# Six-phase trunk of feed-forward and mixer blocks with adaptive normalisation

A Trainium2 kernel in Tile, and a series of changes to it. Each change is traced through the code, then its result is given.

The activations stay in SBUF as eight [128, 512] fp32 tiles xs, and six phases (feed-forward or mixer) update them in turn. Each fp32 operand of the large products is split into a high and a low F32R half, and mm3 issues three matmuls per 128-deep block into a PSUM bank from the six slots of tag mm. Weights pass through the tags raw (4 slots) and wh and wl (8 slots each), while background jobs in bg load modulation weights and prepare weights for later phases at run_bg calls. Each phase ends with a tail over two column halves, during which the next phase's head weights are brought in and the chain generators apply the norms. Tile supplies the semaphores and the slots; inside manual_schedule blocks the named engines keep the order of the code.

## The inputs

The reference program's inputs, by name, type and shape:

~~~text
x: float32 [1, 512, 1024]
c: float32 [1, 1024]
ada_w: float32 [2, 1024, 9216]
ada_b: float32 [2, 9216]
norm_pre: float32 [2, 3, 1024]
norm_post: float32 [2, 3, 1024]
ffn_w13: float32 [2, 2, 1024, 5632]
ffn_w2: float32 [2, 2, 2816, 1024]
ab_w_in: float32 [1, 1024, 2048]
a_conv_w: float32 [1, 4, 512]
a_conv_b: float32 [1, 512]
a_gate_w: float32 [1, 8, 64, 128]
a_gate_b: float32 [1, 8, 128]
a_lam: float32 [1, 512]
b_conv_w: float32 [1, 31, 512]
b_conv_b: float32 [1, 512]
b_norm_g: float32 [1, 512]
b_norm_b: float32 [1, 512]
ab_w_out: float32 [1, 1024, 1024]
c_w_in: float32 [1, 1024, 2048]
c_b_in: float32 [1, 2048]
c_norm_g: float32 [1, 1024]
c_norm_b: float32 [1, 1024]
c_w_s: float32 [1, 8, 128, 128]
c_b_s: float32 [1, 8, 128]
c_w_out: float32 [1, 1024, 1024]
~~~

## The kernel

This version passes the check below. Parts that the changes do not touch are left out, as marked.

~~~python
from contextlib import ExitStack
import concourse.bass as bass
import concourse.tile as tile
from concourse import mybir
from concourse._compat import with_exitstack
F32 = mybir.dt.float32
F32R = mybir.dt.float32r
I32 = mybir.dt.int32
AF = mybir.ActivationFunctionType
ALU = mybir.AluOpType
ADD, SUB, MUL, MAX, MIN = ALU.add, ALU.subtract, ALU.mult, ALU.max, ALU.min
P = 128
D = 1024
T = 512
KT = D // P
CHUNKS = ((0, 7), (7, 14), (14, 22))
NPAIR = 22
EPS = 1e-6
NTAIL, MTAIL = 7, 7
NPART = 2
TMP, TMPH, CP = 4, 6, 2
NPE, NPOOL = 8, 11
ORDER = "v t0 g x0 t1 x1 s0 t2 x2 s1 t3 x3 s2 a0 s3 a1 a2 a3"
MANS = "PAVG"
AHEAD = 2
W_POOL, W_TAP = 1.404, 0.9
W_N = (0.5, 4.0, 0.2, 1.2, 0.3, 2.0, 0.3)
W_S = (5.02, 32.4)
GSQ = {2, 3}
HLAG = 2
HOLD = 1
LATE, LATE_Y = 3, 1
W_0, W_A, W_ST, W_BC, W_UP, W_SQ, W_H = 1.606, 0.51, 1.903, 0.459, 0.81, 2.2, 0.868
W_SQ1 = 0.8
WARM = (3, 8, 7, 10)
SPREAD = (1, 3)
NGRP = 7
LATEBG = 5
SKIP = 4
GEND = (0, 2, 4)
RS_K, RS_M, RS_LAM = 1595932672.0, 0.7968772241196176, 1.7184540125001495
RS_B = (-0.909977446949489, 0.8672014441568064, -0.9214060018510342, 1.468497630945705)
HALVES = ((0, 256), (256, 512))
MODS = {0: ((1, (1, 0, 2)), (2, (1, 0))), 2: ((2, (2,)), (3, (1, 0, 2))), 3: ((4, (1, 0, 2)), (5, (1, 0))), 5: ((5, (2,)),)}
KEEP = {0: (1, 2), 2: (3,), 3: (4, 5)}
def merge(*lists):
    return [x for _, _, x in sorted(((i + 0.5) / len(v), n, x) for n, v in enumerate(lists) for i, x in enumerate(v))]
_VEC = [
# ... lines 49 to 51 left out
_OFF = {}
# ... lines 53 to 56 left out
NVEC = _n
@with_exitstack
def trunk_kernel(ctx: ExitStack, tc: tile.TileContext, a: dict, out: bass.AP):
    nc = tc.nc
    V, S, PE, G = nc.vector, nc.scalar, nc.tensor, nc.gpsimd
    cst = ctx.enter_context(tc.tile_pool(name="cst", bufs=1))
    sb = ctx.enter_context(tc.tile_pool(name="sb", bufs=1))
    ps = ctx.enter_context(tc.tile_pool(name="ps", bufs=1, space=bass.MemoryType.PSUM))
    dram = ctx.enter_context(tc.tile_pool(name="dram", bufs=1, space=bass.MemoryType.DRAM))
    uid = [0]
    def nm(base):
        uid[0] += 1
        return f"{base}_{uid[0]}"
    def t_tmp(w=T):
        if w == 256:
            return sb.tile([P, w], F32, tag="tmph", bufs=TMPH, name=nm("tmph"))
        return sb.tile([P, w], F32, tag="tmp", bufs=TMP, name=nm("tmp"))
    def t_small(w):
        return sb.tile([P, w], F32, tag=f"small{w}", bufs=6, name=nm("sm"))
    def t_hid(dt=F32):
        return sb.tile([P, T], dt, tag="hid", bufs=16, name=nm("hid"))
    def t_y():
        return sb.tile([P, T], F32, tag="y", bufs=8, name=nm("y"))
    def t_raw():
        return sb.tile([P, 1024], F32, tag="raw", bufs=4, name=nm("raw"))
    def t_mm(shape=(P, T)):
        return ps.tile(list(shape), F32, tag="mm", bufs=6, name=nm("mm"))
    def t_st():
        return ps.tile([P, T], F32, tag="st", bufs=2, name=nm("st"))
    xs = [cst.tile([P, T], F32, name=f"x{f}") for f in range(KT)]
    crow = t_raw()
    nc.sync.dma_start(crow[0:1, :], a["c"])
    for f in range(KT):
        nc.sync.dma_start(xs[f], a["x"][f])
    vec = cst.tile([P, NVEC], F32, name="vec")
    def vc(name, i=0, w=None):
        o, n = _OFF[name]
        return vec[:, o + i : o + i + (n - i if w is None else w)]
    ones = cst.tile([P, P], F32, name="ones")
    V.memset(ones, 1.0)
    ident = cst.tile([P, P], F32, name="ident")
    G.affine_select(
        out=ident, in_=ones, pattern=[[-1, P]], compare_op=ALU.is_equal, fill=0.0, base=0, channel_multiplier=1
    )
    cb = cst.tile([P, D], F32, name="cb")
    modc = cst.tile([P, 144], F32, name="modc")
    drv = cst.tile([P, 144], F32, name="drv")
    def dcol(ph, typ, f, w=1):
        o = ph * 24 + typ * 8 + f
        return drv[:, o : o + w]
    def ada_block(ph, typ, f, w=None):
        i = ph * 24 + typ * 8 + f
        w = t_raw() if w is None else w
        nc.sync.dma_start(w, a["ada_w"][i])
        V.scalar_tensor_tensor(w, w, 0.5, cb, op0=MUL, op1=MUL, accum_out=modc[:, i : i + 1])
    def ada_fin(ph, typ, f, w):
        i = ph * 24 + typ * 8 + f
        m = modc[:, i : i + w]
        d = dcol(ph, typ, f, w)
        n = ph * 8 + f
        if w == 1:
            if typ == 0:
                V.tensor_scalar(d, m, vc("ada_b", i, 1), None, op0=ADD)
            else:
                V.tensor_scalar(d, m, b1[:, f : f + 1], vc("pre", n, 1), op0=ADD, op1=MUL)
            return
        if typ == 0:
            V.tensor_tensor(d, m, vc("ada_b", i, w), op=ADD)
            return
        V.tensor_tensor(m, m, vc("ada_b", i, w), op=ADD)
        V.scalar_tensor_tensor(d, m, 1.0, vc("pre" if typ == 1 else "post", n, w), op0=ADD, op1=MUL)
        if typ == 2 and ph % 3 != 1:
            V.tensor_scalar(d, d, 0.5, None, op0=MUL)
    def ada_jobs(ph, typs):
        jobs = []
        for typ in typs:
            for f in range(KT):
                def job(typ=typ, f=f):
                    ada_block(ph, typ, f)
                    if f == KT - 1:
                        ada_fin(ph, typ, 0, KT)
                jobs.append(job)
        return jobs
    bg = []
    fence = [None]
    def set_fence():
        fence[0] = next(i for i in reversed(nc.cur_bb.bb.instructions) if i.engine == nc.vector.engine)
    bgn, later = [0, 0, 0], []
    def set_slots(n, skip=0):
        bgn[:] = [n - skip, len(bg), -skip]
    def run_bg(every=False):
        n, total, i = bgn
        if i < 0:
            bgn[2] += 1
            return
        bgn[2] = i + 1
        stores, later[:] = later[:], []
        for go in stores:
            go()
        k = len(bg) if every else max(0, len(bg) - total * max(0, n - i - 1) // n)
        for _ in range(k):
            if fence[0] is None:
                bg.pop(0)()
            else:
                with tc.issue_after(fence[0]):
                    bg.pop(0)()
        if every:
            for go in later:
                go()
            later.clear()
    class Flow:
        def __init__(self):
            self.t, self.gens, self.busy = 0.0, [], False
        def tick(self, dt):
            self.t += dt
# ... lines 172 to 174 left out
            for g in list(self.gens):
                while g in self.gens and g[0] <= self.t:
                    w = next(g[1], None)
                    if w is None:
                        self.gens.remove(g)
                    else:
                        g[0] = max(g[0], self.t - 0.5) + w
            self.busy = False
        def start(self, gen, delay=0.0):
            self.gens.append([self.t + delay, gen])
# ... lines 185 to 191 left out
        def until(self, g, cond):
            self.busy = True
            while not cond():
                next(g)
            self.busy = False
    flow = Flow()
    def load_w(src, cols, eng=V):
        return split_w(fetch_w(src, cols), cols, eng)
    def fetch_w(src, cols):
        raw = t_raw()
        nc.sync.dma_start(raw[:, :cols], src)
        return raw
    def t_w():
        return (
            sb.tile([P, 1024], F32R, tag="wh", bufs=8, name=nm("wh")),
            sb.tile([P, 1024], F32R, tag="wl", bufs=8, name=nm("wl")),
        )
    def split_w(raw, cols, eng):
        wh, wl = t_w()
        S.activation(wh[:, :cols], raw[:, :cols], AF.Copy)
        eng.tensor_tensor(wl[:, :cols], raw[:, :cols], wh[:, :cols].bitcast(F32), op=SUB)
        return wh, wl
    def split(hi, lo, src, scale=None):
        if scale is None:
            S.activation(hi, src, AF.Copy)
            V.tensor_tensor(lo, src, hi.bitcast(F32), op=SUB)
        else:
            S.activation(hi, src, AF.Copy, scale=scale)
            V.scalar_tensor_tensor(lo, src, scale, hi.bitcast(F32), op0=MUL, op1=SUB)
    def mm3(o, w, c0, hi, lo, start, stop, shared=False):
        wh, wl = w[0][:, c0 : c0 + P], w[1][:, c0 : c0 + P]
        PE.matmul(o, lhsT=wh, rhs=hi, start=start, stop=False, skip_group_check=shared)
        PE.matmul(o, lhsT=wl, rhs=hi, start=False, stop=False, skip_group_check=shared)
        PE.matmul(o, lhsT=wh, rhs=lo, start=False, stop=stop, skip_group_check=shared)
        flow.tick(3 * o.shape[1] / 2400)
    def rsqrt(src, scale):
        w = src.shape[1]
        v, y, q, t = t_small(w), t_small(w), t_small(w), t_small(w)
        V.tensor_scalar(v, src, scale * RS_LAM, EPS * RS_LAM, op0=MUL, op1=ADD)
        V.tensor_scalar(y.bitcast(I32), v.bitcast(I32), -0.5, RS_K, op0=MUL, op1=ADD)
        V.tensor_tensor(q, y, y, op=MUL)
        if w <= 2:
            for i in range(w):
                c = slice(i, i + 1)
                V.tensor_scalar(q[:, c], q[:, c], v[:, c], -RS_M, op0=MUL, op1=ADD)
        else:
            V.tensor_tensor(q, q, v, op=MUL)
            V.tensor_scalar(q, q, -RS_M, None, op0=ADD)
        V.scalar_tensor_tensor(t, q, RS_B[0], q, op0=ADD, op1=MUL)
        V.scalar_tensor_tensor(t, t, RS_B[1], q, op0=ADD, op1=MUL)
        V.scalar_tensor_tensor(t, t, RS_B[2], q, op0=ADD, op1=MUL)
        V.scalar_tensor_tensor(y, t, RS_B[3], y, op0=ADD, op1=MUL)
        return y
    def rms_stat(ssq):
        n = ssq.w // P
        st = t_st()
        parts = [ssq.acc] + [t for t, _ in ssq.queue]
        for k, t in enumerate(parts):
            for i in range(n):
                PE.matmul(
                    st[:, i : i + 1], lhsT=t[:, i * P : (i + 1) * P], rhs=ones[:, 0:1],
                    start=(k == 0 and i == 0), stop=(k == len(parts) - 1), skip_group_check=True,
                )
        return rsqrt(st[:, :n], 1.0 / D)
    def rms_bcast(y):
        n = y.shape[1]
        bc = t_st()
        for i in range(n):
# ... lines 260 to 263 left out
    hh = [cst.tile([P, T], F32R, name=f"hh{f}") for f in range(KT)]
    hl = [cst.tile([P, T], F32R, name=f"hl{f}") for f in range(KT)]
    class SumSq:
        def __init__(self, w, late):
            self.w, self.late = w, late
            self.n = 0
            self.acc = None
            self.queue = []
        def add(self, src):
            self.n += 1
            if self.n == 1:
                t = t_tmp(T) if self.w == T else sb.tile([P, 256], F32, tag="acc", bufs=3, name=nm("acc"))
                self.acc = t
            else:
                t = t_tmp(self.w)
            S.activation(t, src, AF.Square)
            if self.n > KT - self.late:
                self.queue.append((t, lambda: V.tensor_tensor(self.acc, self.acc, t, op=ADD)))
            elif self.n > 1:
                G.tensor_tensor(self.acc, self.acc, t, op=ADD)
        def finish(self):
            while self.queue:
                self.queue.pop(0)[1]()
    def pre_h(ph, f, bc, lo, hi, t):
        V.scalar_tensor_tensor(t, xs[f][:, lo:hi], dcol(ph, 1, f), bc, op0=MUL, op1=MUL)
        S.activation(hh[f][:, lo:hi], t, AF.Identity, bias=dcol(ph, 0, f))
        return lambda: V.scalar_tensor_tensor(
            hl[f][:, lo:hi], t, dcol(ph, 0, f), hh[f][:, lo:hi].bitcast(F32), op0=ADD, op1=SUB
        )
    have, spread_done = {}, set()
    def chain(ph, ys, ssq, lo, hi, last):
        if not (last and lo):
            ssq.finish()
        yield W_A
        y = rms_stat(ssq)
        yield W_ST
        bc = rms_bcast(y)
        yield W_BC
        sq = SumSq(hi - lo, LATE)
        def scaled(f):
            y = ys[f][:, lo:hi]
            V.scalar_tensor_tensor(y, y, dcol(ph, 2, f), bc, op0=MUL, op1=MUL)
        scaled(0)
        for f in range(KT):
            if f < KT - 1:
                scaled(f + 1)
            e = G if last and lo and f in GEND else V
            e.tensor_tensor(xs[f][:, lo:hi], xs[f][:, lo:hi], ys[f][:, lo:hi], op=ADD)
            if last:
                nc.sync.dma_start(out[f * P : (f + 1) * P, lo:hi], xs[f][:, lo:hi])
            else:
                sq.add(xs[f][:, lo:hi])
            yield W_UP
        if last:
            return
        if lo:
            yield W_SQ1
        else:
            sq.finish()
            yield W_SQ
        y = rms_stat(sq)
        yield W_ST
        bc = rms_bcast(y)
        spread_done.add((ph, lo))
        yield W_BC
        low = []
        for f in range(KT):
            low.append(pre_h(ph + 1, f, bc, lo, hi, ys[f][:, lo:hi]))
            if f >= HLAG:
                low.pop(0)()
                have[lo] += 1
            yield W_H
        for go in low:
            go()
            have[lo] += 1
            yield W_H / 2
    class Ready:
        def prepare(self):
            self.kept = {}
            def job(k):
                cols = self.cols
                w = load_w(self.src[k], cols)
                d = [dram.tile([P, cols], F32, tag=nm("kept"), name=nm("kept")) for _ in range(2)]
                self.kept[k] = d
                def store():
                    for i in range(2):
                        nc.sync.dma_start(d[i], w[i].bitcast(F32)[:, :cols])
                later.append(store)
            return [lambda k=k: job(k) for k in range(KT)]
        def bring(self, k):
            self.w[k] = t_w()
            for i in range(2):
                nc.sync.dma_start(self.w[k][i].bitcast(F32)[:, : self.cols], self.kept[k][i])
    class PairHead(Ready):
        def __init__(self, src, evac, n=3):
            self.src, self.evac_pair, self.n = src, evac, n
            self.cols = 2 * n * P
            self.w, self.raw = {}, {}
            self.banks = {}
        def fetch(self, k):
            self.raw[k] = fetch_w(self.src[k], 2 * self.n * P)
        def split(self, k, eng):
            self.w[k] = split_w(self.raw.pop(k), 2 * self.n * P, eng)
        def alloc(self, lo, hi):
            if hi - lo == T:
                prs = [(t_mm(), t_mm()) for _ in range(3)] + [(t_st(), t_st())]
                self.banks[lo] = [(g[:, :], u[:, :]) for g, u in prs]
                return False
            prs = [t_mm((P, 2, 256)) for _ in range(3)]
            self.banks[lo] = [(t[:, 0, :], t[:, 1, :]) for t in prs]
            return True
        def mm_start(self, k):
            ops = [(b, (2 * p + s) * P) for p in range(self.n) for s, b in enumerate(self.banks[0][p])]
            order = [(0, hh[k]), (0, hl[k]), (1, hh[k])]
            for i, (part, h) in enumerate(order):
                for b, c in ops:
                    PE.matmul(
                        b, lhsT=self.w[k][part][:, c : c + P], rhs=h, start=(k == 0 and i == 0),
                        stop=(k == KT - 1 and i == 2),
                    )
        def mm_last(self, k):
# ... lines 385 to 398 left out
        def mm(self, lo, hi):
            shared = self.alloc(lo, hi)
            return [lambda k=k: self.mm_k(k, lo, hi, shared) for k in range(KT)]
        def evac(self, lo, hi):
            for p in range(self.n):
                self.evac_pair(p, *self.banks[lo][p], lo, hi)
    class FFN:
        def __init__(self, ph, n):
            self.ph = ph
            self.r, self.w2 = a[f"w13r{n}"], [a[f"w2{c}{n}"] for c in range(3)]
            self.hid = {}
            self.j0 = 4 if ph == 0 else 3
            self.head = PairHead(a[f"w13h{n}"], self.evac, self.j0)
        def evac(self, j, g, u, lo, hi):
            if j not in self.hid:
                self.hid[j] = (t_hid(F32R), t_hid(F32R))
            h, l = self.hid[j]
            t = t_tmp(hi - lo)
            S.activation(t, g, AF.Tanh, scale=0.5)
            V.scalar_tensor_tensor(t, t, 1.0, g, op0=ADD, op1=MUL)
            V.scalar_tensor_tensor(t, t, 0.5, u, op0=MUL, op1=MUL)
            split(h[:, lo:hi], l[:, lo:hi], t)
        def pair(self, j, last):
            wg = load_w(self.r[2 * (j - self.j0)], 1024)
            g = t_mm()
            for k in range(KT):
                mm3(g, wg, k * P, hh[k], hl[k], k == 0, k == KT - 1)
            if not last:
                run_bg()
            wu = load_w(self.r[2 * (j - self.j0) + 1], 1024)
            u = t_mm()
            for k in range(KT):
                mm3(u, wu, k * P, hh[k], hl[k], k == 0, k == KT - 1)
            self.evac(j, g, u, 0, T)
            if not last:
                run_bg()
        def down(self, c, f, w, lo, hi):
            o = t_mm((P, hi - lo))
            self.acc_j(o, c, w, lo, hi, range(*CHUNKS[c]))
            self.down_out(o, c, f, lo, hi)
        def down_two(self, c):
            j0, j1 = CHUNKS[c]
            part = []
            for f in range(2):
                part.append((t_mm(), self.w2_unit(c, f)))
                self.acc_j(part[f][0], c, part[f][1], 0, T, range(j0, j1 - 1))
                run_bg()
            for f, (o, w) in enumerate(part):
                self.acc_j(o, c, w, 0, T, [j1 - 1])
                self.down_out(o, c, f, 0, T)
        def acc_j(self, o, c, w, lo, hi, js):
            j0, j1 = CHUNKS[c]
            for j in js:
                h, l = self.hid[j]
                mm3(o, w, (j - j0) * P, h[:, lo:hi], l[:, lo:hi], j == j0, j == j1 - 1)
        def down_out(self, o, c, f, lo, hi):
            if c == 0:
                S.activation(self.ys[f][:, lo:hi], o, AF.Copy)
            else:
                V.tensor_tensor(self.ys[f][:, lo:hi], self.ys[f][:, lo:hi], o, op=ADD)
        def w2_unit(self, c, f):
            j0, j1 = CHUNKS[c]
            return load_w(self.w2[c][f], (j1 - j0) * P)
        def rest(self):
            self.ys = [t_y() for _ in range(KT)]
            self.ssq = [SumSq(256, LATE_Y) for _ in range(2)]
            set_slots(2 * (NPAIR - self.j0 - len(CHUNKS)) + 2 * KT + (LATEBG if self.ph == 0 else 0), SKIP if self.ph == 0 else 0)
            for c, (j0, j1) in enumerate(CHUNKS):
                for j in range(max(j0, self.j0), j1):
                    self.pair(j, j == j1 - 1)
                if c < 2:
                    self.down_two(c)
                for f in range(2, KT) if c < 2 else range(KT - NTAIL):
                    w = self.w2_unit(c, f)
                    self.down(c, f, w, 0, T)
                    run_bg()
                    if c == 2:
                        for i, (lo, hi) in enumerate(HALVES):
                            self.ssq[i].add(self.ys[f][:, lo:hi])
            self.wt = {f: self.w2_unit(2, f) for f in range(KT - NTAIL, KT)}
        def tail(self, i):
            lo, hi = HALVES[i]
            def step(f):
                self.down(2, f, self.wt[f], lo, hi)
                self.ssq[i].add(self.ys[f][:, lo:hi])
            return [lambda f=f: step(f) for f in range(KT - NTAIL, KT)]
    class Proj:
        def rest_proj(self):
            self.ys = [None] * KT
            self.ssq = [SumSq(256, LATE_Y) for _ in range(2)]
            for f in range(KT - MTAIL):
                w = load_w(self.wo[f], 1024)
                self.one(f, w, 0, T)
                for i, (lo, hi) in enumerate(HALVES):
                    self.ssq[i].add(self.ys[f][:, lo:hi])
            self.wt = {f: load_w(self.wo[f], 1024) for f in range(KT - MTAIL, KT)}
        def one(self, f, w, lo, hi):
            o = t_mm((P, hi - lo))
            for k in range(KT):
                mm3(o, w, k * P, self.pr[k][0][:, lo:hi], self.pr[k][1][:, lo:hi], k == 0, k == KT - 1)
            if self.ys[f] is None:
                self.ys[f] = t_y()
            S.activation(self.ys[f][:, lo:hi], o, AF.Copy)
        def tail(self, i):
            lo, hi = HALVES[i]
            def step(f):
                self.one(f, self.wt[f], lo, hi)
                self.ssq[i].add(self.ys[f][:, lo:hi])
            return [lambda f=f: step(f) for f in range(KT - MTAIL, KT)]
    def feat(src, w, c0=0):
        o = t_mm()
        for k in range(KT):
            mm3(o, w, c0 + k * P, hh[k], hl[k], k == 0, k == KT - 1)
        return o
    lows = {}
    def low_jobs(srcs):
        def job(key, src, cols):
            wl = load_w(src, cols)[1]
            lows[key] = dram.tile([P, cols], F32, tag=nm("low"), name=nm("low"))
            later.append(lambda: nc.sync.dma_start(lows[key], wl.bitcast(F32)[:, :cols]))
        return [lambda v=v: job(*v) for v in srcs]
    class MixAB(Proj):
        def __init__(self, ph):
            self.ph = ph
            self.wo = a["ab_out"]
            self.v = {}
            self.pr = [None] * KT
            self.head = PairHead(a["ab_h"], self.evac)
        def early(self):
            u = {"v": 0, "g": 1, **{f"x{j}": 2 + j for j in range(4)}, **{f"a{j}": 6 + j for j in range(4)}}
            src = lambda o: (a["ab_r"][u[o]], 1024) if o in u else (a["b_diag"][int(o[1])], NPE * P)
            return low_jobs([(o, *src(o)) for o in ORDER.split() if o[0] != "s"])
        def evac(self, j, val, gate, lo, hi):
            if j not in self.v:
                self.v[j] = t_y()
            t = t_tmp(hi - lo)
            S.activation(t, gate, AF.Tanh, scale=0.5)
            V.scalar_tensor_tensor(self.v[j][:, lo:hi], t, 1.0, val, op0=ADD, op1=MUL)
        def consts(self):
            self.bw = cst.tile([P, 124], F32, name="bw")
            V.tensor_scalar(self.bw, vc("bcw"), 0.5, None, op0=MUL)
            self.hb = cst.tile([P, 4], F32, name="hb")
            V.tensor_scalar(self.hb, vc("bnb"), 0.5, None, op0=MUL)
            self.grp = cst.tile([P, 2], F32, name="grp")
# ... lines 543 to 549 left out
            self.cen = cst.tile([P, P], F32, name="cen")
            V.tensor_tensor(self.cen, ident, blk, op=SUB)
            self.decay()
        def decay(self):
            lam = vc("lam")
            k = lambda n: cst.tile([P, 4], F32, name=n)
            x, n, r, e, q, s = k("dx"), k("dn"), k("dr"), k("de"), k("dq"), k("ds")
            it = cst.tile([P, 4], I32, name="di")
# ... lines 558 to 588 left out
            self.gbh = cst.tile([P, 8], F32, name="gbh")
# ... lines 590 to 598 left out
        def taps(self):
            rest = [s for s in range(2, 31) if s % 2 or s >= 2 * NPE]
            n = len(rest)
            pool = [s for i, s in enumerate(rest) if i * NPOOL // n != (i + 1) * NPOOL // n]
            return pool, [s for s in rest if s not in pool]
        def conv_pool(self):
            for j in range(4):
# ... lines 606 to 612 left out
                for s in self.taps()[0]:
                    q = sb.tile([P, T], F32, tag="cp", bufs=CP, name=nm("cp"))
# ... lines 615 to 618 left out
        def conv_dve(self):
            for j in range(4):
                while j not in self.ad:
                    yield 0.3
                yield 0.3
                v, ad = self.v[j], self.ad[j]
                w = lambda s: self.bw[:, j * 31 + 30 - s : j * 31 + 31 - s]
                for s in self.taps()[1]:
                    V.scalar_tensor_tensor(ad[:, s:], v[:, : T - s], w(s), ad[:, s:], op0=MUL, op1=ADD)
                    yield W_TAP
                while j not in self.cv:
                    yield 0.3
                yield W_N[0]
                V.tensor_tensor(self.cv[j], self.cv[j], ad, op=ADD)
                flow.start(self.norm_b(j), W_N[1])
        def norm_b(self, j):
# ... lines 635 to 640 left out
            cs = t_tmp()
            S.activation(cs, c, AF.Copy, scale=vc("bng", j, 1))
            yield W_N[3]
            st = t_st()
            for i in range(4):
                PE.matmul(
                    st[:, 2 * i : 2 * i + 2], lhsT=sq[:, i * P : (i + 1) * P], rhs=self.grp, start=True, stop=True
                )
            flow.t += 1.7
            yield W_N[4]
            y8 = rsqrt(st[:, :8], 1.0)
            ex = t_tmp()
            V.tensor_copy(ex.rearrange("p (i c) -> p i c", c=64), y8.unsqueeze(2).to_broadcast([P, 8, 64]))
            yield W_N[5]
            bc = t_st()
            for i in range(4):
                PE.matmul(
                    bc[:, i * P : (i + 1) * P], lhsT=ex[:, i * P : (i + 1) * P], rhs=ident, start=True, stop=True
                )
            flow.t += 0.85
# ... lines 661 to 663 left out
            t = t_tmp()
            S.activation(t, cs, AF.Tanh, bias=self.hb[:, j : j + 1], scale=0.5)
            S.activation(cs, cs, AF.Identity, bias=vc("bnb", j, 1))
            yield 1.4
            V.scalar_tensor_tensor(cs, t, 1.0, cs, op0=ADD, op1=MUL)
            yield 0.7
            h, l = t_hid(F32R), t_hid(F32R)
            S.activation(h, cs, AF.Copy, scale=0.5)
            yield 0.7
            V.scalar_tensor_tensor(l, cs, 0.5, h.bitcast(F32), op0=MUL, op1=SUB)
# ... lines 674 to 684 left out
        def gates(self, j):
            while j not in self.x:
                flow.tick(0.2)
            x = self.x[j]
# ... lines 689 to 693 left out
        def recur(self, j, x, gr, gi):
            rt = t_raw()
            r, t = rt[:, :T], rt[:, T:]
            S.activation(r, gr, AF.Tanh, bias=self.gbh[:, j : j + 1], scale=0.5)
            S.activation(gi, gi, AF.Tanh, bias=self.gbh[:, 4 + j : 5 + j], scale=0.5)
            c = slice(j, j + 1)
            S.activation(t, r, AF.Tanh, scale=self.cq[:, c], bias=self.cq[:, c])
            S.activation(r, r, AF.Exp, scale=self.ch[:, c], bias=self.ch[:, c])
            yield 1.0
            V.scalar_tensor_tensor(x, gi, 1.0, x, op0=ADD, op1=MUL)
            yield 1.8
            V.scalar_tensor_tensor(t, r, 1.0, t, op0=ADD, op1=MUL)
            yield 0.6
            V.tensor_scalar(r, t, -1.0, 1.0, op0=MUL, op1=ADD)
            V.scalar_tensor_tensor(t, t, 2.0, t, op0=SUB, op1=MUL)
            yield 1.0
            if j % 2 == 0:
                while j + 1 not in self.sq:
                    yield 0.3
            self.sq.add(j)
            S.activation(t, t, AF.Sqrt, scale=-0.25)
            yield 2.0
            V.tensor_tensor(t, t, x, op=MUL)
# ... lines 717 to 719 left out
        def gated(self, j, o):
            yield 0.2
            while j not in self.y or not self.sq >= GSQ:
                yield 0.3
            x = self.y[j]
# ... lines 725 to 729 left out
            yield 0.7
            S.activation(h, x, AF.Copy)
            yield 0.7
            V.tensor_tensor(l, x, h.bitcast(F32), op=SUB)
            self.pr[j] = (h, l)
        def evac3(self, val, gate):
            yield 0.2
            t = t_tmp()
            S.activation(t, gate, AF.Tanh, scale=0.5)
            yield 0.5
            v = t_y()
# ... lines 741 to 744 left out
        def vsplit(self, j):
            vs = sb.tile([P, 1024], F32R, tag="wl", bufs=8, name=nm("vs"))
            S.activation(vs[:, :T], self.v[j], AF.Copy, scale=0.5)
            yield 0.7
            V.scalar_tensor_tensor(vs[:, T:], self.v[j], 0.5, vs[:, :T].bitcast(F32), op0=MUL, op1=SUB)
            self.vs[j] = vs
        def rest(self):
            self.gw = [t_hid(), t_hid()]
            for i in range(2):
                nc.sync.dma_start(self.gw[i], a["gate_w"][:, i * T : (i + 1) * T])
            self.cv, self.ad, self.vs, self.x, self.y, self.sq = {}, {}, {}, {}, {}, set()
            r = lambda n: (a["ab_r"][n], 1024)
            d = lambda j: (a["b_diag"][j], NPE * P)
            unit_of = {"v": r(0), "g": r(1)}
            for j in range(4):
                unit_of[f"t{j}"], unit_of[f"x{j}"], unit_of[f"a{j}"] = d(j), r(2 + j), r(6 + j)
            order = ORDER.split()
            srcs = [(o, *unit_of[o]) for o in order if o in unit_of] + [(None, self.wo[f], 1024) for f in range(KT)]
            ready = []
            def loads():
                while srcs:
                    while len(ready) > AHEAD:
                        yield 0.3
                    key, src, cols = srcs.pop(0)
                    raw = fetch_w(src, cols)
                    wh, wl = t_w()
                    S.activation(wh[:, :cols], raw[:, :cols], AF.Copy)
                    if len(ready) > 1:
                        yield 1.0
                    if key in lows:
                        nc.sync.dma_start(wl.bitcast(F32)[:, :cols], lows[key])
                    else:
                        V.tensor_tensor(
                            wl[:, :cols], raw[:, :cols], wh[:, :cols].bitcast(F32), op=SUB
                        )
                    ready.append((wh, wl))
                    if len(ready) > 1:
                        yield 1.0
            ld = loads()
            flow.start(ld)
            def wait(cond):
                while not cond():
                    flow.tick(0.2)
            def unit():
                wait(lambda: ready)
                return ready.pop(0)
            def ax(j):
                flow.start(self.conv4(j, feat(None, unit())))
            def ag(j):
                flow.start(self.gated(j, feat(None, unit())))
            def taps(j):
                wait(lambda: j in self.vs)
                self.conv_pe(j, unit())
# ... lines 798 to 813 left out
            for f in range(NPART):
                self.wt[f] = unit()
                part[f] = t_mm()
                for k in range(4):
                    wait(lambda: self.pr[k] is not None)
                    self.acc_k(part[f], f, [k], 0, T)
            for f in range(KT - MTAIL):
                for k in range(4, KT):
                    wait(lambda: self.pr[k] is not None)
                    self.acc_k(part[f], f, [k], 0, T)
                self.put(f, part[f], 0, T)
                for i, (lo, hi) in enumerate(HALVES):
                    self.ssq[i].add(self.ys[f][:, lo:hi])
            wait(lambda: self.pr[7] is not None)
            for f in range(NPART, KT):
                self.wt[f] = unit()
# ... lines 830 to 837 left out
        def put(self, f, o, lo, hi):
            if self.ys[f] is None:
                self.ys[f] = t_y()
            S.activation(self.ys[f][:, lo:hi], o, AF.Copy)
        def tail(self, i):
            lo, hi = HALVES[i]
            def step(f):
                if f in self.part:
                    o = self.part[f][:, lo:hi]
                    self.acc_k(o, f, range(4, KT), lo, hi)
                else:
                    o = t_mm((P, hi - lo))
                    self.acc_k(o, f, range(KT), lo, hi)
                self.put(f, o, lo, hi)
                self.ssq[i].add(self.ys[f][:, lo:hi])
            return [lambda f=f: step(f) for f in range(KT - MTAIL, KT)]
    class MixC(Proj, Ready):
        def __init__(self, ph):
            self.ph = ph
            self.wo = a["c_out"]
            self.head = self
            self.src, self.cols = a["c_v"], 1024
            self.w, self.raw = {}, {}
            self.banks = {}
            self.v = {}
            self.pr = [None] * KT
# ... lines 864 to 868 left out
            def step(grp, k):
                if k == 0:
                    for g in grp:
                        self.banks[g] = t_mm()
                wh, wl = self.w[k]
                for t, fh in grp:
                    o = self.banks[t, fh]
                    h, l = hh[k][:, t * P : (t + 1) * P], hl[k][:, t * P : (t + 1) * P]
                    c = slice(fh * T, (fh + 1) * T)
                    PE.matmul(o, lhsT=h, rhs=wl[:, c], start=(k == 0), stop=False)
                    PE.matmul(o, lhsT=h, rhs=wh[:, c], start=False, stop=False)
                    PE.matmul(o, lhsT=l, rhs=wh[:, c], start=False, stop=(k == KT - 1))
                    flow.tick(3 * T / 2400)
            return [lambda g=g, k=k: step(g, k) for g in groups for k in range(KT)]
        def consts(self):
            self.bias = t_raw()
            nc.sync.dma_start(self.bias, a["c_bv"].partition_broadcast(P))
# ... lines 886 to 905 left out
        def evac(self, lo, hi):
            for t in range(lo // P, hi // P):
                stats = t_small(12)
                for fh in range(2):
                    self.v[t, fh] = t_hid()
                    v = self.v[t, fh]
                    V.tensor_tensor(v, self.banks[t, fh], self.bias[:, fh * T : (fh + 1) * T], op=ADD)
                    S.activation(v, v, AF.Gelu_apprx_tanh)
                    V.bn_stats(stats[:, 6 * fh : 6 * fh + 6], v)
                mv = t_small(2)
                V.bn_aggr(mv, stats)
                y = rsqrt(mv[:, 1:2], 1.0)
                for fh in range(2):
                    v = self.v[t, fh]
                    V.tensor_scalar(v, v, mv[:, 0:1], y, op0=SUB, op1=MUL)
# ... lines 921 to 937 left out
        def rest(self):
            self.spatial()
            u = {}
            for j in range(KT):
                o = feat(None, load_w(a["c_u"][j], 1024))
                u[j] = t_y()
                S.activation(u[j], o, AF.Gelu_apprx_tanh, bias=vc("cbu", j, 1))
                if j >= 2:
                    self.mixed(j - 2, u[j - 2])
            for j in range(KT - 2, KT):
                self.mixed(j, u[j])
            self.rest_proj()
    phases = [FFN(0, 0), MixAB(1), FFN(2, 1), FFN(3, 2), MixC(4), FFN(5, 3)]
    ph = phases[0]
    with tc.manual_schedule(engines={nc.tensor.engine, nc.vector.engine, nc.scalar.engine, nc.sync.engine}):
        tag = lambda t: sb.tile([P, 1024], F32, tag=t, bufs=8, name=nm("ad"))
        def spread(i):
            c = slice(i * T, (i + 1) * T)
            S.activation(cb[:, c], co[i], AF.Tanh, scale=0.5)
            V.scalar_tensor_tensor(cb[:, c], cb[:, c], 1.0, co[i], op0=ADD, op1=MUL)
# ... lines 958 to 961 left out
        def spin(n):
            for _ in range(n):
                PE.matmul(warm, lhsT=ones, rhs=xs[0], start=True, stop=True)
# ... lines 965 to 967 left out
        def add(i, j):
            V.tensor_tensor(sqs[i], sqs[i], sqs[j], op=ADD)
# ... lines 970 to 982 left out
        def turn(n):
            for _ in range(n):
                PE.matmul(warm[:, :P], lhsT=ones, rhs=xs[0][:, :P], start=True, stop=True)
# ... lines 986 to 996 left out
        b1 = cst.tile([P, KT], F32, name="b1")
        V.tensor_scalar(b1, vc("ada_b", KT, KT), 1.0, None, op0=ADD)
        def fin(f):
            ada_fin(0, 1, f, 1)
            ada_fin(0, 0, f, 1)
        def norm(f, by):
            V.tensor_tensor(sqs[f], xs[f], by, op=MUL)
        rest = {}
        def high(f):
            S.activation(hh[f], sqs[f], AF.Identity, scale=dcol(0, 1, f), bias=dcol(0, 0, f))
            rest[f] = t_tmp()
            S.activation(rest[f], hh[f].bitcast(F32), AF.Identity, scale=-1.0, bias=dcol(0, 0, f))
        def low(f):
            V.scalar_tensor_tensor(hl[f], sqs[f], dcol(0, 1, f), rest.pop(f), op0=MUL, op1=ADD)
        bcs = t_hid()
        ph.head.fetch(0)
        def weights(f):
            raw = ph.head.raw.pop(f)
            wh, wl = ph.head.w[f] = t_w()
            S.activation(wh, raw, AF.Copy)
            return lambda: V.tensor_tensor(wl, raw, wh.bitcast(F32), op=SUB)
        fin(0)
        norm(0, bc)
        wlow = weights(0)
        S.activation(bcs, bc, AF.Copy)
        ph.head.alloc(0, T)
        for f in range(KT):
            if f:
                wlow = weights(f)
            high(f)
            parts = [wlow, lambda: low(f)]
            for go in parts if f < KT - 1 else parts[::-1]:
                go()
            if f < KT - 1:
                norm(f + 1, bcs)
                blk(f + 1, 1)
                blk(f + 1, 0)
                fin(f + 1)
                ph.head.fetch(f + 1)
            ph.head.mm_start(f) if f < NGRP else ph.head.mm_last(f)
        ph.head.evac(0, T)
    set_fence()
    for n, ph in enumerate(phases):
        last = n == len(phases) - 1
        if n == 0:
            bg.extend(ada_jobs(0, (2,)))
        jobs = [ada_jobs(m, typs) for m, typs in MODS.get(n, ())] + [phases[m].head.prepare() for m in KEEP.get(n, ())]
        if n == 0:
            jobs.append(phases[1].early())
        tail = []
        if n == 0:
            jobs[1], tail = jobs[1][:-LATEBG], jobs[1][-LATEBG:]
        bg.extend(merge(*jobs) + tail)
        eng = {"P": nc.tensor.engine, "A": nc.scalar.engine, "V": nc.vector.engine, "G": nc.gpsimd.engine}
        with tc.manual_schedule(engines={eng[e] for e in (MANS if n == 1 else "P")}):
            ph.rest()
        if n:
            run_bg(every=True)
        nxt = None if last else phases[n + 1]
        if hasattr(nxt, "consts"):
            with tc.issue_after(fence[0]):
                nxt.consts()
        with tc.manual_schedule(engines={nc.tensor.engine, nc.vector.engine}):
            free = 8 - len(ph.wt)
            units = [] if last else list(range(KT))
            for k in range(0 if last else free):
                nxt.head.bring(units.pop(0))
            for i, step in enumerate(ph.tail(0)):
                step()
                if n == 0:
                    run_bg(every=i == LATEBG - 1)
            have.update({0: 0, 256: 0})
            first = chain(n, ph.ys, ph.ssq[0], 0, 256, last)
            flow.start(first, W_0)
            for step in ph.tail(1):
                step()
                if units:
                    nxt.head.bring(units.pop(0))
            while units:
                nxt.head.bring(units.pop(0))
            def second_half():
                yield from chain(n, ph.ys, ph.ssq[1], 256, 512, last)
                if not last:
                    nxt.head.evac(0, 256)
            second = second_half()
            flow.start(second, W_0)
            if last:
                flow.flush()
                break
            steps, held = nxt.head.mm(0, 256), []
            for k, step in enumerate(steps):
                if k < KT:
                    flow.until(first, lambda: have[0] > k)
                held.append(step)
                if k < len(steps) - HOLD:
                    held.pop(0)()
            flow.until(second, lambda: (n, 256) in spread_done)
# ... lines 1094 to 1121 left out
    def kmajor(w, tiles):
        k = w.reshape(w.shape[0] // P, P, w.shape[1] // P, P)
        return k[:, :, tiles].reshape(k.shape[0], P, len(tiles) * P)
    def mmajor(w, tiles):
        k = w.reshape(w.shape[0] // P, P, w.shape[1] // P, P)
        return k[:, :, tiles].transpose(2, 1, 0, 3).reshape(len(tiles), P, k.shape[0] * P)
# ... lines 1128 to 1158 left out
def kernel(**inputs):
# ... lines 1160 to 1166 left out
    for name, v in _lay_out(inputs).items():
        arrays[f"in_{name}_dram"] = v
        args[name] = nc.dram_tensor(
            f"in_{name}_dram", v.shape, _mybir.dt.from_np(v.dtype), kind="ExternalInput"
        ).ap()
    out = nc.dram_tensor("out_0_dram", (D, T), F32, kind="ExternalOutput").ap()
# ... lines 1173 to 1177 left out
~~~

## The check

Each version is built for the chip and then run in the instruction-level simulator with its race detector on. The run must end, and the outputs must be finite and agree with the reference within bounds. A version can fail by a data race (a PSUM bank conflict among them), a semaphore race, a deadlock, NaN or inf, wrong values, a read of memory that it has not written, or a refusal by the build. The simulator fills memory that was never written with NaN and refuses most reads of bytes that still belong to an earlier tile. Tile gives a tile its slot at its first write; tiles of one tag take their slots in the order in which the code first writes them, while other ready work may be reordered; a deadlock over slots is found when the kernel is built.

## Change 1, to the kernel above

This one passes the check and is taken as given; a later change starts from it.

~~~diff
--- before.py
+++ after.py
@@ -141,11 +141,11 @@
     fence = [None]
     def set_fence():
         fence[0] = next(i for i in reversed(nc.cur_bb.bb.instructions) if i.engine == nc.vector.engine)
-    bgn, later = [0, 0, 0], []
-    def set_slots(n, skip=0):
-        bgn[:] = [n - skip, len(bg), -skip]
+    bgn, later = [0, 0, 0, 0], []
+    def set_slots(n, skip=0, keep=0):
+        bgn[:] = [n - skip, len(bg) - keep, -skip, keep]
     def run_bg(every=False):
-        n, total, i = bgn
+        n, total, i, keep = bgn
         if i < 0:
             bgn[2] += 1
             return
@@ -153,7 +153,7 @@
         stores, later[:] = later[:], []
         for go in stores:
             go()
-        k = len(bg) if every else max(0, len(bg) - total * max(0, n - i - 1) // n)
+        k = len(bg) if every else max(0, len(bg) - keep - total * max(0, n - i - 1) // n)
         for _ in range(k):
             if fence[0] is None:
                 bg.pop(0)()
~~~

## Change 2, to the kernel above

~~~diff
--- before.py
+++ after.py
@@ -104,9 +104,12 @@
     def dcol(ph, typ, f, w=1):
         o = ph * 24 + typ * 8 + f
         return drv[:, o : o + w]
+    flip = [0]
     def ada_block(ph, typ, f, w=None):
         i = ph * 24 + typ * 8 + f
-        w = t_raw() if w is None else w
+        if w is None:
+            flip[0] ^= 1
+            w = sb.tile([P, 1024], F32, tag="wh" if flip[0] else "wl", bufs=8, name=nm("ad"))
         nc.sync.dma_start(w, a["ada_w"][i])
         V.scalar_tensor_tensor(w, w, 0.5, cb, op0=MUL, op1=MUL, accum_out=modc[:, i : i + 1])
     def ada_fin(ph, typ, f, w):
@@ -242,6 +245,22 @@
         V.scalar_tensor_tensor(t, t, RS_B[2], q, op0=ADD, op1=MUL)
         V.scalar_tensor_tensor(y, t, RS_B[3], y, op0=ADD, op1=MUL)
         return y
+    def rsqrt_bank(src, scale, bank):
+        w = src.shape[1]
+        y, q, t = [bank[:, 64 + 16 * i : 64 + 16 * i + w] for i in range(3)]
+        v, ys, qs, r = t_small(w), t_small(w), t_small(w), t_small(w)
+        V.tensor_scalar(v, src, scale * RS_LAM, EPS * RS_LAM, op0=MUL, op1=ADD)
+        for o in (y, ys):
+            V.tensor_scalar(o.bitcast(I32), v.bitcast(I32), -0.5, RS_K, op0=MUL, op1=ADD)
+        V.tensor_tensor(q, y, ys, op=MUL)
+        V.tensor_tensor(t, q, v, op=MUL)
+        for o in (q, qs):
+            V.tensor_scalar(o, t, -RS_M, None, op0=ADD)
+        V.scalar_tensor_tensor(t, q, RS_B[0], qs, op0=ADD, op1=MUL)
+        V.scalar_tensor_tensor(t, t, RS_B[1], qs, op0=ADD, op1=MUL)
+        V.scalar_tensor_tensor(t, t, RS_B[2], qs, op0=ADD, op1=MUL)
+        V.scalar_tensor_tensor(r, t, RS_B[3], ys, op0=ADD, op1=MUL)
+        return r
     def rms_stat(ssq):
         n = ssq.w // P
         st = t_st()
@@ -338,22 +357,24 @@
             have[lo] += 1
             yield W_H / 2
     class Ready:
-        def prepare(self):
-            self.kept = {}
+        def prepare(self, low_only=False):
+            self.kept, parts = {}, ((1,) if low_only else (0, 1))
             def job(k):
                 cols = self.cols
                 w = load_w(self.src[k], cols)
-                d = [dram.tile([P, cols], F32, tag=nm("kept"), name=nm("kept")) for _ in range(2)]
+                d = {i: dram.tile([P, cols], F32, tag=nm("kept"), name=nm("kept")) for i in parts}
                 self.kept[k] = d
                 def store():
-                    for i in range(2):
+                    for i in parts:
                         nc.sync.dma_start(d[i], w[i].bitcast(F32)[:, :cols])
                 later.append(store)
             return [lambda k=k: job(k) for k in range(KT)]
         def bring(self, k):
             self.w[k] = t_w()
-            for i in range(2):
-                nc.sync.dma_start(self.w[k][i].bitcast(F32)[:, : self.cols], self.kept[k][i])
+            if 0 not in self.kept[k]:
+                S.activation(self.w[k][0][:, : self.cols], fetch_w(self.src[k], self.cols)[:, : self.cols], AF.Copy)
+            for i, d in self.kept[k].items():
+                nc.sync.dma_start(self.w[k][i].bitcast(F32)[:, : self.cols], d)
     class PairHead(Ready):
         def __init__(self, src, evac, n=3):
             self.src, self.evac_pair, self.n = src, evac, n
@@ -527,7 +548,8 @@
         def early(self):
             u = {"v": 0, "g": 1, **{f"x{j}": 2 + j for j in range(4)}, **{f"a{j}": 6 + j for j in range(4)}}
             src = lambda o: (a["ab_r"][u[o]], 1024) if o in u else (a["b_diag"][int(o[1])], NPE * P)
-            return low_jobs([(o, *src(o)) for o in ORDER.split() if o[0] != "s"])
+            units = [(o, *src(o)) for o in ORDER.split() if o[0] != "s"]
+            return low_jobs(units + [(f"o{f}", self.wo[f], 1024) for f in range(KT)])
         def evac(self, j, val, gate, lo, hi):
             if j not in self.v:
                 self.v[j] = t_y()
@@ -648,7 +670,7 @@
                 )
             flow.t += 1.7
             yield W_N[4]
-            y8 = rsqrt(st[:, :8], 1.0)
+            y8 = rsqrt_bank(st[:, :8], 1.0, st)
             ex = t_tmp()
             V.tensor_copy(ex.rearrange("p (i c) -> p i c", c=64), y8.unsqueeze(2).to_broadcast([P, 8, 64]))
             yield W_N[5]
@@ -704,7 +726,7 @@
             yield 1.8
             V.scalar_tensor_tensor(t, r, 1.0, t, op0=ADD, op1=MUL)
             yield 0.6
-            V.tensor_scalar(r, t, -1.0, 1.0, op0=MUL, op1=ADD)
+            S.activation(r, t, AF.Identity, scale=-1.0, bias=ones[:, 0:1])
             V.scalar_tensor_tensor(t, t, 2.0, t, op0=SUB, op1=MUL)
             yield 1.0
             if j % 2 == 0:
@@ -759,7 +781,7 @@
             for j in range(4):
                 unit_of[f"t{j}"], unit_of[f"x{j}"], unit_of[f"a{j}"] = d(j), r(2 + j), r(6 + j)
             order = ORDER.split()
-            srcs = [(o, *unit_of[o]) for o in order if o in unit_of] + [(None, self.wo[f], 1024) for f in range(KT)]
+            srcs = [(o, *unit_of[o]) for o in order if o in unit_of] + [(f"o{f}", self.wo[f], 1024) for f in range(KT)]
             ready = []
             def loads():
                 while srcs:
@@ -1040,7 +1062,7 @@
         last = n == len(phases) - 1
         if n == 0:
             bg.extend(ada_jobs(0, (2,)))
-        jobs = [ada_jobs(m, typs) for m, typs in MODS.get(n, ())] + [phases[m].head.prepare() for m in KEEP.get(n, ())]
+        jobs = [ada_jobs(m, typs) for m, typs in MODS.get(n, ())] + [phases[m].head.prepare(n == 0) for m in KEEP.get(n, ())]
         if n == 0:
             jobs.append(phases[1].early())
         tail = []
~~~

The change moves ada_block tiles to tags wh and wl, stores only low halves for some heads, precomputes lows for ab_out, and adds rsqrt_bank. Two things are to be checked: whether every background job run during ph.tail(0) can get its wh or wl slot while ph.wt and bring hold theirs, and whether each rsqrt_bank instruction reads at most one tensor from PSUM.

early() now returns 14 + 8 = 22 jobs, so phase 0 queues 8 + (24 + 11 + 8 + 8 + 22) + 5 = 86. With n = 47 the last call in rest, i = 42, leaves 86 * 4 // 47 = 7: o7, one ada_block, and the LATEBG five. ph.wt then takes seven wh slots and the first bring the eighth.

The first tail(0) step's run_bg leaves 86 * 3 // 47 = 5, so o7 runs there. Its Copy into wh needs a ninth slot, freed only when tail(1) finishes with wt[1]. Vector order is manual, so o7's subtraction holds back down_out for f = 2 to 7. Those six steps own all six mm slots; tail(1)'s first matmul needs a seventh, and tensor order is manual too. The circle is closed. The ada_block jobs behind o7 also want wh or wl, a second fault, but o7 precedes them in tag and vector order.

In rsqrt_bank each instruction reads at most one of src, y, q and t from PSUM; v, ys and qs are SBUF tiles.

Verdict: it deadlocks.

Result: the version deadlocked.

~~~text
DeadlockException: Deadlock detected!
Tile hid_731_3911 (needed by I-3913, InstDMACopy from kernel.py::776) is waiting for a slot of tag 'hid' of pool 'sb' (bufs=16); all of that tag's slots are held by hid_428_2108, hid_429_2109, hid_446_2195, hid_447_2196, hid_473_2291, hid_474_2292, hid_492_2380, hid_493_2381, hid_514_2468, hid_515_2469, hid_537_2561, hid_538_2562, hid_560_2652, hid_561_2653, hid_576_2730, hid_577_2731.
Tile wh_619_2942 (needed by I-2944, InstActivation from kernel.py::214) is waiting for a slot of tag 'wh' of pool 'sb' (bufs=8); all of that tag's slots are held by wh_592_2787, wh_595_2793, wh_598_2799, wh_601_2805, wh_604_2811, wh_607_2817, wh_610_2823, wh_613_2904.
[cut]
~~~

## Change 3, to the kernel above

~~~diff
--- before.py
+++ after.py
@@ -704,7 +704,7 @@
             yield 1.8
             V.scalar_tensor_tensor(t, r, 1.0, t, op0=ADD, op1=MUL)
             yield 0.6
-            V.tensor_scalar(r, t, -1.0, 1.0, op0=MUL, op1=ADD)
+            S.activation(r, t, AF.Identity, scale=-1.0, bias=ones[:, 0:1])
             V.scalar_tensor_tensor(t, t, 2.0, t, op0=SUB, op1=MUL)
             yield 1.0
             if j % 2 == 0:
@@ -759,7 +759,7 @@
             for j in range(4):
                 unit_of[f"t{j}"], unit_of[f"x{j}"], unit_of[f"a{j}"] = d(j), r(2 + j), r(6 + j)
             order = ORDER.split()
-            srcs = [(o, *unit_of[o]) for o in order if o in unit_of] + [(None, self.wo[f], 1024) for f in range(KT)]
+            srcs = [(o, *unit_of[o]) for o in order if o in unit_of] + [(f"o{f}", self.wo[f], 1024) for f in range(KT)]
             ready = []
             def loads():
                 while srcs:
~~~

The change computes 1 - t in recur on the scalar engine with ones as bias, and gives the ab_out entries of srcs the keys o0 to o7. Two things are to be checked: whether the activation reads t before the next vector instruction overwrites it, without a cycle in the manual order, and whether loads() fills wl correctly for keys that early() never puts in lows.

The new activation reads t and writes r. t comes from the vector instruction just ahead, `V.scalar_tensor_tensor(t, r, 1.0, t, ...)`, and is overwritten by the one just after, `V.scalar_tensor_tensor(t, t, 2.0, t, ...)`. Tile sees a read after the first write and a write after that read, and puts a wait on each. MANS is "PAVG" in phase 1, so scalar and vector both keep code order; each of these waits points to an instruction earlier in the code, and no circle can form. The old r was read by the first vector instruction, which has ended before r is rewritten. `V.memset(ones, 1.0)` makes the bias 1, so r is 1 - t. r and t are halves of one raw tile, and no new slot is asked for.

early() fills lows with 14 keys: v, g, t0 to t3, x0 to x3 and a0 to a3. None of o0 to o7 is among them, so `if key in lows` is false for the eight ab_out units, and the vector subtraction of wh from raw fills wl. The key None took that branch too.

Verdict: it passes the check.

Result: the version passed the check.

## Change 4, on top of change 1

~~~diff
--- before.py
+++ after.py
@@ -104,9 +104,14 @@
     def dcol(ph, typ, f, w=1):
         o = ph * 24 + typ * 8 + f
         return drv[:, o : o + w]
+    flip, tail_on = [0], []
     def ada_block(ph, typ, f, w=None):
         i = ph * 24 + typ * 8 + f
-        w = t_raw() if w is None else w
+        if w is None and tail_on:
+            w = t_raw()
+        elif w is None:
+            flip[0] ^= 1
+            w = sb.tile([P, 1024], F32, tag="wh" if flip[0] else "wl", bufs=8, name=nm("ad"))
         nc.sync.dma_start(w, a["ada_w"][i])
         V.scalar_tensor_tensor(w, w, 0.5, cb, op0=MUL, op1=MUL, accum_out=modc[:, i : i + 1])
     def ada_fin(ph, typ, f, w):
@@ -242,6 +247,22 @@
         V.scalar_tensor_tensor(t, t, RS_B[2], q, op0=ADD, op1=MUL)
         V.scalar_tensor_tensor(y, t, RS_B[3], y, op0=ADD, op1=MUL)
         return y
+    def rsqrt_bank(src, scale, bank):
+        w = src.shape[1]
+        y, q, t = [bank[:, 64 + 16 * i : 64 + 16 * i + w] for i in range(3)]
+        v, ys, qs, r = t_small(w), t_small(w), t_small(w), t_small(w)
+        V.tensor_scalar(v, src, scale * RS_LAM, EPS * RS_LAM, op0=MUL, op1=ADD)
+        for o in (y, ys):
+            V.tensor_scalar(o.bitcast(I32), v.bitcast(I32), -0.5, RS_K, op0=MUL, op1=ADD)
+        V.tensor_tensor(q, y, ys, op=MUL)
+        V.tensor_tensor(t, q, v, op=MUL)
+        for o in (q, qs):
+            V.tensor_scalar(o, t, -RS_M, None, op0=ADD)
+        V.scalar_tensor_tensor(t, q, RS_B[0], qs, op0=ADD, op1=MUL)
+        V.scalar_tensor_tensor(t, t, RS_B[1], qs, op0=ADD, op1=MUL)
+        V.scalar_tensor_tensor(t, t, RS_B[2], qs, op0=ADD, op1=MUL)
+        V.scalar_tensor_tensor(r, t, RS_B[3], ys, op0=ADD, op1=MUL)
+        return r
     def rms_stat(ssq):
         n = ssq.w // P
         st = t_st()
@@ -338,8 +359,8 @@
             have[lo] += 1
             yield W_H / 2
     class Ready:
-        def prepare(self):
-            self.kept = {}
+        def prepare(self, low_only=False):
+            self.kept, parts = {}, ((1,) if low_only else (0, 1))
             def job(k):
                 cols = self.cols
                 w = load_w(self.src[k], cols)
@@ -462,7 +483,8 @@
         def rest(self):
             self.ys = [t_y() for _ in range(KT)]
             self.ssq = [SumSq(256, LATE_Y) for _ in range(2)]
-            set_slots(2 * (NPAIR - self.j0 - len(CHUNKS)) + 2 * KT + (LATEBG if self.ph == 0 else 0), SKIP if self.ph == 0 else 0)
+            skip, keep = (SKIP, LATEBG) if self.ph == 0 else (0, 0)
+            set_slots(2 * (NPAIR - self.j0 - len(CHUNKS)) + 2 * KT + KT - NTAIL, skip, keep)
             for c, (j0, j1) in enumerate(CHUNKS):
                 for j in range(max(j0, self.j0), j1):
                     self.pair(j, j == j1 - 1)
@@ -475,6 +497,9 @@
                     if c == 2:
                         for i, (lo, hi) in enumerate(HALVES):
                             self.ssq[i].add(self.ys[f][:, lo:hi])
+            for go in later:
+                go()
+            later.clear()
             self.wt = {f: self.w2_unit(2, f) for f in range(KT - NTAIL, KT)}
         def tail(self, i):
             lo, hi = HALVES[i]
@@ -527,7 +552,8 @@
         def early(self):
             u = {"v": 0, "g": 1, **{f"x{j}": 2 + j for j in range(4)}, **{f"a{j}": 6 + j for j in range(4)}}
             src = lambda o: (a["ab_r"][u[o]], 1024) if o in u else (a["b_diag"][int(o[1])], NPE * P)
-            return low_jobs([(o, *src(o)) for o in ORDER.split() if o[0] != "s"])
+            units = [(o, *src(o)) for o in ORDER.split() if o[0] != "s"]
+            return low_jobs(units + [(f"o{f}", self.wo[f], 1024) for f in range(KT)])
         def evac(self, j, val, gate, lo, hi):
             if j not in self.v:
                 self.v[j] = t_y()
@@ -648,7 +674,7 @@
                 )
             flow.t += 1.7
             yield W_N[4]
-            y8 = rsqrt(st[:, :8], 1.0)
+            y8 = rsqrt_bank(st[:, :8], 1.0, st)
             ex = t_tmp()
             V.tensor_copy(ex.rearrange("p (i c) -> p i c", c=64), y8.unsqueeze(2).to_broadcast([P, 8, 64]))
             yield W_N[5]
@@ -704,7 +730,7 @@
             yield 1.8
             V.scalar_tensor_tensor(t, r, 1.0, t, op0=ADD, op1=MUL)
             yield 0.6
-            V.tensor_scalar(r, t, -1.0, 1.0, op0=MUL, op1=ADD)
+            S.activation(r, t, AF.Identity, scale=-1.0, bias=ones[:, 0:1])
             V.scalar_tensor_tensor(t, t, 2.0, t, op0=SUB, op1=MUL)
             yield 1.0
             if j % 2 == 0:
@@ -759,7 +785,7 @@
             for j in range(4):
                 unit_of[f"t{j}"], unit_of[f"x{j}"], unit_of[f"a{j}"] = d(j), r(2 + j), r(6 + j)
             order = ORDER.split()
-            srcs = [(o, *unit_of[o]) for o in order if o in unit_of] + [(None, self.wo[f], 1024) for f in range(KT)]
+            srcs = [(o, *unit_of[o]) for o in order if o in unit_of] + [(f"o{f}", self.wo[f], 1024) for f in range(KT)]
             ready = []
             def loads():
                 while srcs:
@@ -1040,7 +1066,7 @@
         last = n == len(phases) - 1
         if n == 0:
             bg.extend(ada_jobs(0, (2,)))
-        jobs = [ada_jobs(m, typs) for m, typs in MODS.get(n, ())] + [phases[m].head.prepare() for m in KEEP.get(n, ())]
+        jobs = [ada_jobs(m, typs) for m, typs in MODS.get(n, ())] + [phases[m].head.prepare(n == 0) for m in KEEP.get(n, ())]
         if n == 0:
             jobs.append(phases[1].early())
         tail = []
@@ -1061,10 +1087,13 @@
             units = [] if last else list(range(KT))
             for k in range(0 if last else free):
                 nxt.head.bring(units.pop(0))
+            tail_on.append(n)
             for i, step in enumerate(ph.tail(0)):
                 step()
                 if n == 0:
-                    run_bg(every=i == LATEBG - 1)
+                    bgn[:] = [1, 0, 0, max(0, LATEBG - 1 - i)]
+                    run_bg()
+            tail_on.clear()
             have.update({0: 0, 256: 0})
             first = chain(n, ph.ys, ph.ssq[0], 0, 256, last)
             flow.start(first, W_0)
~~~

The change moves most ada_block tiles to wh and wl, holds LATEBG jobs for the tail, flushes later in rest, precomputes ab_out lows, and adds rsqrt_bank. Two things are to be checked: whether only jobs that need no wh or wl slot remain in bg when ph.tail(0) starts, and whether rsqrt_bank's PSUM columns are written before being read, at most one PSUM input per instruction.

FFN.rest calls run_bg 47 times in phase 0: 30 in pair, 16 in the down steps of chunks 0 and 1, one in chunk 2. set_slots gets 30 + 16 + 1 = 47, skip 4 and keep 5 with 86 jobs, so n = 43, total = 81, and i runs from 0 to 42. At i = 41, 81 // 43 = 1 job stays above the five kept, and o7 has been popped. Call 42 issues o7's store and pops phase 1's last ada_block. The five left are ada_block jobs; tail_on is [0], a true list, so each takes t_raw, one per step by `max(0, LATEBG - 1 - i)`. Seven ph.wt units and one brought unit fill wh and wl, and no job asks for a ninth. In phases 2, 3 and 5 set_slots gets 32 + 16 + 1 = 49 for 49 calls and keep 0, so the last call in rest empties bg.

In rsqrt_bank y, q and t are columns 64-71, 80-87 and 96-103 of st, clear of the matmuls' columns 0-7. The vector engine writes y, then q, then t, each before its first read. Their partners ys, v and qs lie in SBUF, which meets the one-PSUM-input limit on the Trainium skill's PSUM page.

Verdict: it passes the check.

Result: the version passed the check.
